# A change to a kernel

A Trainium2 kernel in raw Bass. Each change is traced through the code before it is run; then its result is given, and at the end why.

## The inputs

From the reference program:

~~~python
D_MODEL = 1024
BATCH = 1
SEQ = 256
DEPTH = 1
LRU_HEADS = 8
LRU_WIDTH = D_MODEL // 2
LRU_HEAD_DIM = LRU_WIDTH // LRU_HEADS
LRU_CONV = 4
LRU_C = 8.0
ATTN_HEADS = 8
ATTN_WIDTH = D_MODEL // 2
HEAD_DIM = ATTN_WIDTH // ATTN_HEADS
MIX_WIDTH = LRU_WIDTH + ATTN_WIDTH
IN_WIDTH = 2 * LRU_WIDTH + 3 * ATTN_WIDTH
MOBA_BLOCK = 256
MOBA_TOPK = 3
Q_CHUNK = 32
D_FF = 2816
FFN_CONV = 3
EPS = 1e-6
kernel_name = 'hybrid_rglru_moba_convffn'
_drawn_inputs = setup_inputs
def setup_inputs(seed: int = 0) -> dict:
    key = jax.random.key(seed)
    ks = jax.random.split(key, 24)
    f32 = jnp.float32
    def nrm(k, shape, scale):
        return jax.random.normal(k, shape, f32) * scale
    def gain(k, n):
        return 1.0 + 0.05 * jax.random.normal(k, (DEPTH, n), f32)
    u = jax.random.uniform(ks[11], (DEPTH, LRU_WIDTH), f32, 0.9, 0.999)
    a_base = u ** (1.0 / LRU_C)
    return {
        'x': nrm(ks[0], (BATCH, SEQ, D_MODEL), 1.0),
        'mix_norm_g': gain(ks[1], D_MODEL),
        'w_in': nrm(ks[2], (DEPTH, D_MODEL, IN_WIDTH), D_MODEL ** -0.5),
        'lru_conv_w': nrm(ks[3], (DEPTH, LRU_CONV, LRU_WIDTH), LRU_CONV ** -0.5),
        'lru_conv_b': nrm(ks[4], (DEPTH, LRU_WIDTH), 0.02),
        'lru_w_a': nrm(ks[5], (DEPTH, LRU_HEADS, LRU_HEAD_DIM, LRU_HEAD_DIM), LRU_HEAD_DIM ** -0.5),
        'lru_b_a': nrm(ks[6], (DEPTH, LRU_WIDTH), 0.02),
        'lru_w_i': nrm(ks[7], (DEPTH, LRU_HEADS, LRU_HEAD_DIM, LRU_HEAD_DIM), LRU_HEAD_DIM ** -0.5),
        'lru_b_i': nrm(ks[8], (DEPTH, LRU_WIDTH), 0.02),
        'lru_lambda': jnp.log(a_base) - jnp.log1p(-a_base),
        'q_norm_g': gain(ks[9], HEAD_DIM),
        'k_norm_g': gain(ks[10], HEAD_DIM),
        'lru_out_g': gain(ks[12], LRU_WIDTH),
        'attn_out_g': gain(ks[13], ATTN_WIDTH),
        'w_out': nrm(ks[14], (DEPTH, MIX_WIDTH, D_MODEL), MIX_WIDTH ** -0.5),
        'ffn_norm_g': gain(ks[15], D_MODEL),
        'w_up': nrm(ks[16], (DEPTH, D_MODEL, 2 * D_FF), D_MODEL ** -0.5),
        'ffn_conv_w': nrm(ks[17], (DEPTH, FFN_CONV, 2 * D_FF), FFN_CONV ** -0.5),
        'ffn_conv_b': nrm(ks[18], (DEPTH, 2 * D_FF), 0.02),
        'w_down': nrm(ks[19], (DEPTH, D_FF, D_MODEL), D_FF ** -0.5),
    }
def setup_inputs(seed=0):
    import zlib
    import numpy as np
    out = dict(_drawn_inputs(seed))
    spreads = {}
    factors = {'lru_b_a': 21.553, 'lru_b_i': 8.0, 'ffn_conv_b': 4.836}
    for name, (base, spread) in spreads.items():
        noise = np.random.default_rng([zlib.crc32(name.encode()), seed]).standard_normal(out[name].shape)
        drawn = base * np.exp(spread * noise) if base else spread * noise
        out[name] = jnp.asarray(drawn.astype(out[name].dtype))
    for name, factor in factors.items():
        out[name] = (out[name] * factor).astype(out[name].dtype)
    return out
~~~

## The kernel

This version passes the check below. Parts that the changes do not touch are left out, as marked.

~~~python
from contextlib import ExitStack
import concourse.bass as bass
from concourse import mybir
F32 = mybir.dt.float32
F32R = mybir.dt.float32r
ACT = mybir.ActivationFunctionType
ALU = mybir.AluOpType
AX_X = mybir.AxisListType.X
P = 128
HALF = P // 2
D_MODEL = 1024
SEQ = 256
LRU_WIDTH = 512
LRU_HEADS = 8
LRU_HEAD_DIM = LRU_WIDTH // LRU_HEADS
LRU_CONV = 4
LRU_C = 8.0
ATTN_WIDTH = 512
HEADS = 8
HEAD_DIM = ATTN_WIDTH // HEADS
D_FF = 2816
FFN_CONV = 3
EPS = 1e-6
KC = D_MODEL // P
TT = SEQ // P
LC = LRU_WIDTH // P
STEPS = D_FF // P
UNIT = 1024
RAW = 6
RING = 6
WARM_UP = 11
F_CUT = 384
POOL_HEADS = 4
MASKED = -3.0e38
KEYS = [P, 2 * P]
KEY_AT = [0, P]
SCORES = sum(KEYS)
U_Q, U_K, U_X, U_Y, U_V, U_O = 0, 4, 8, 12, 16, 20
VECTOR_HI = (1, 0, 2, 17, 18, 20, 21, 19, 22, 31)
VECTOR_AHEAD = (20, 21, 22, 31)
U_FFN = 28
U_SPARE = U_FFN + 2
LOOP_STEPS = 4
PASSES = (STEPS - 2) // LOOP_STEPS
LOOP_UNITS = 3 * LOOP_STEPS
LAG = 2
PEELED = LAG + LOOP_STEPS
U_LAST = U_FFN + 3 * STEPS - 1
UNITS = U_LAST + 1
DMAS = UNITS // 2
assert LRU_WIDTH == ATTN_WIDTH
assert (STEPS - 2) % LOOP_STEPS == 0 and LOOP_UNITS % RING == 0 and LOOP_UNITS == 2 * RAW and UNITS % 2 == 0
def up_units(s):
    at = U_FFN + max(3 * s - 1, 0)
    return at, at + 1
def down_unit(s):
    return U_LAST if s == STEPS - 1 else U_FFN + 3 * s + 4
CONSUMED = list(range(U_FFN))
# ... lines 59 to 61 left out
USED = {u: n + 1 for n, u in enumerate(CONSUMED)}
assert sorted(USED) == list(range(UNITS))
HI_ORDER = ((0, 2), (0, 3), (1, 0), (1, 1), (1, 2), (1, 3), (0, 4), (0, 5), (1, 4), (1, 5),
            (0, 6), (0, 7), (1, 6), (1, 7))
LO_ORDER = ((0, 2), (0, 3), (1, 0), (1, 1), (1, 2), (1, 3), (0, 4), (1, 4), (0, 5), (1, 5),
            (0, 6), (1, 6), (0, 7), (1, 7))
LO_UNITS = (1, 0)
MIX_G, CONV_W, CONV_B, B_A, B_I, LAMBDA = 0, 8, 24, 28, 32, 36
LRU_G, ATTN_G, FFN_G, Q_G, K_G = 40, 44, 48, 56, 57
FFN_W, FFN_B = 58, 58 + FFN_CONV * 2 * STEPS
N_PAR = FFN_B + 2 * STEPS
def build_layer(nc, x, stream, params, gates, out):
    with ExitStack() as ctx:
        def sb(name, shape, dt=F32):
            return ctx.enter_context(nc.sbuf_tensor(name, shape, dt))
        def sem(name):
            return ctx.enter_context(nc.semaphore(name))
        bank = [ctx.enter_context(nc.psum_tensor(f"bank{b}", [P, 512], F32)) for b in range(8)]
# ... lines 80 to 92 left out
        ygate = sb("ygate", [P, LC, SEQ])
# ... lines 94 to 107 left out
        def flat(t):
            return t[:, :, :].rearrange("p c t -> p (c t)")
        prob_home = (*((flat(qk_tok), SCORES * j) for j in range(5)),
                     (flat(v_tok), 0), (flat(p_T), 7 * SCORES), (flat(v_tok), SCORES))
        probs = [tile[:, at:at + SCORES] for tile, at in prob_home]
# ... lines 113 to 146 left out
        hi_done, lo_done, unit_used = sem("hi_done"), sem("lo_done"), sem("unit_used")
# ... lines 148 to 156 left out
        gates_done, gates_read = sem("gates_done"), sem("gates_read")
# ... lines 158 to 167 left out
        scores, shifted, probs_done = sem("scores"), sem("shifted"), sem("probs_done")
# ... lines 169 to 178 left out
        tap_g, tap_v, prod_done, act_hi_done = sem("tap_g"), sem("tap_v"), sem("prod_done"), sem("act_hi_done")
        cross_out, joined_g, joined_v = sem("cross_out"), sem("joined_g"), sem("joined_v")
        chain = sem("chain")
        pool_chain = sem("pool_chain")
        down_done, final = sem("down_done"), sem("final")
        last_added = sem("last_added")
        def raw_unit(u):
            return raw[(u // 2) % RAW][:, UNIT * (u % 2):UNIT * (u % 2 + 1)]
        def hi_tile(u):
            return w_spare if u == U_SPARE else w_hi[u % RING]
        def by_chunk(tile):
            return tile[:, :].rearrange("p (kc n) -> p kc n", kc=KC)
        def up_bank(s, which):
            return bank[(0, 1, 6, 7)[2 * (s % 2) + which]]
        Q_ACC, K_ACC, X_ACC = bank[0:2], bank[2:4], bank[4:8]
        Y_ACC, V_ACC = bank[2:4], bank[4:6]
        QK_T = bank[0:4]
        S_BANK, P_BANK = (*bank[0:4], *bank[0:2], *bank[4:6]), (*bank[6:8], *bank[0:2])
        OUT_SUM, A_ACC = bank[5][:, 0:2 * TT], (bank[4], bank[2])
        Y_PIECES = ((0, slice(0, 512), bank[0][:, 0:512]), (0, slice(512, 1024), bank[1][:, 0:512]),
                    (1, slice(0, 512), bank[6][:, 0:512]), (1, slice(512, 1024), bank[7][:, 0:512]))
        A_PIECES = ((0, slice(0, 512), bank[2][:, 0:512]), (0, slice(512, 1024), bank[3][:, 0:512]),
                    (1, slice(0, 512), bank[4][:, 0:512]), (1, slice(512, 768), bank[5][:, 0:256]),
                    (1, slice(768, 1024), bank[7][:, 0:256]))
        DOWN = (bank[4], bank[5], bank[2], bank[3])
        END_PIECES = ((0, slice(0, 512), DOWN[0][:, 0:512]), (0, slice(512, 1024), DOWN[1][:, 0:512]),
                      (1, slice(0, 512), DOWN[2][:, 0:512]), (1, slice(512, 768), DOWN[3][:, 0:256]),
                      (1, slice(768, 1024), bank[1][:, 0:256]))
        def hi_count(u):
            return u + 1 - sum(v <= u for v in VECTOR_HI)
        def lo_count(u):
            return LO_UNITS.index(u) + 1 if u in LO_UNITS else u + 1
        def x_at(m, kc):
            tile, at = (bank[2 + kc % 4], kc // 4) if m == 0 else (bank[6 + kc // 4], kc % 4)
            return tile[:, P * at:P * (at + 1)]
        GATE_ORDER = (0, 2, 1, 3)
        def gate_acc(g, c):
            at = SEQ * (1 - c // 2)
            return X_ACC[2 * (c % 2) + g][:, at:at + SEQ]
        def f_at(m, kc):
            return bank[((2, 3, 6, 4), (2, 3, 4, 5))[m][kc % 4]][:, P * (kc // 4):P * (kc // 4 + 1)]
        def a_at(c):
            return A_ACC[c // 2][:, SEQ * (c % 2):SEQ * (c % 2 + 1)]
        def slope(h):
            return 2.0 ** (-8.0 * (h + 1) / HEADS)
        def at_pass(it, per, value):
            return value if it is None else it * per + value
        block = ctx.enter_context(nc.Block())
        @block.sync
        def _(sp):
            x_t = x[0].rearrange("(m p) d -> m p d", p=P)
            sp.dma_start(x_tok[:, 0, :], x_t[0]).then_inc(x_landed[0], 16)
            sp.dma_start(raw[0][:, :], stream[0]).then_inc(raw_landed[0], 16)
            sp.dma_start(x_tok[:, 1, :], x_t[1]).then_inc(x_landed[1], 16)
            sp.dma_start(par[:, :], params).then_inc(par_landed, 16)
            for n in range(1, RAW):
                sp.dma_start(raw[n][:, :], stream[n]).then_inc(raw_landed[n], 16)
            sp.wait_ge(unit_used, 2)
            def reload(n, units_split):
                sp.wait_ge(lo_done, units_split)
                if isinstance(n, int):
                    src = stream[n]
                else:
                    src = stream[bass.ds(n, 1)].rearrange("one p c -> (one p) c")
                return src
# ... lines 244 to 256 left out
        def _(pool):
# ... lines 258 to 273 left out
            pool.dma_start(w_gate.rearrange("p g c j -> p (g c j)"), gates).then_inc(gates_landed, 16)
            pool.wait_ge(dist_done, 1 + HEADS)
            for h in range(POOL_HEADS):
                pool.wait_ge(row_rec_done, h // 2 + 1)
                for m in range(TT):
                    part = probs[h][:, KEY_AT[m]:KEY_AT[m] + KEYS[m]]
                    pool.tensor_scalar(part, part, row_rec[:, h, m:m + 1], None, ALU.mult).then_inc(probs_scaled, 1)
        @block.scalar
        def _(act):
            def hi(u, it=None):
                act.wait_ge(raw_landed[(u // 2) % RAW], at_pass(it, 16, 16 * (u // 2 // RAW + 1)))
                if u >= RING and u != U_SPARE:
                    act.wait_ge(unit_used, at_pass(it, LOOP_UNITS, USED[u - RING]))
                act.activation(hi_tile(u)[:, :], raw_unit(u), ACT.Copy).then_inc(hi_done, 1)
            def his(*units):
                for u in units:
                    hi(u)
            act.wait_ge(consts, 1)
            act.activation(warm_out, eps, ACT.Sqrt).then_inc(warm, 1)
            def x_square(m, cols):
                act.wait_ge(x_landed[m], 16)
                act.activation(flat(ygate)[:, cols], x_tok[:, m, cols], ACT.Square,
                               accum_out=x_ss[:, m:m + 1]).then_inc(x_sq, 1)
            def x_root(m, bias):
                act.wait_ge(x_sq, m + 1)
                act.activation(x_rms[:, m:m + 1], x_ss[:, m:m + 1], ACT.Sqrt, bias=bias,
                               scale=1.0 / D_MODEL).then_inc(x_rms_done, 1)
            def x_scale(m):
                act.wait_ge(x_rec, m + 1)
                act.activation(x_norm[m][:, 0:F_CUT], x_tok[:, m, 0:F_CUT], ACT.Copy,
                               scale=x_rstd[:, m:m + 1]).then_inc(x_normed[m], 1)
            def x_ready(m, kc):
                act.wait_ge(xT[m], kc % 4 + 1 if m == 0 else kc // 4 + 1)
            def plain(kc):
                x_ready(0, kc)
                act.activation(h_plain[:, kc, 0:P], x_at(0, kc), ACT.Copy,
                               scale=mix_g[:, kc:kc + 1]).then_inc(plain_done, 1)
            def h_part(m, kc):
                x_ready(m, kc)
                if m == 0 and kc >= 6:
                    act.wait_ge(hT_lo, LO_ORDER.index((0, kc - 4)) + 1)
                act.activation(h_hi[:, kc, P * m:P * (m + 1)], x_at(m, kc), ACT.Copy,
                               scale=mix_g[:, kc:kc + 1]).then_inc(hT_hi, 1)
            def plain_hi(kc):
                act.wait_ge(plain_done, 2)
                act.activation(h_hi[:, kc, 0:P], h_plain[:, kc, 0:P], ACT.Copy).then_inc(hT_hi, 1)
# ... lines 320 to 337 left out
            act.wait_ge(par_landed, 16)
            def squares(g, acc, last_unit):
                act.wait_ge(unit_used, last_unit + 1)
                if g >= 1:
                    act.wait_ge(qk_sum, g)
                act.activation(sq_tok, acc[:, :], ACT.Square).then_inc(qk_sq, 1)
            def roots(g):
                act.wait_ge(qk_sum, g + TT)
                act.activation(qk_rms[:, g:g + TT, :], qk_ss[:, g:g + TT, :], ACT.Sqrt, bias=eps,
                               scale=1.0 / HEAD_DIM).then_inc(qk_rms_done, 1)
            def conv_first(c):
                act.wait_ge(unit_used, U_X + c + 1)
                w3 = CONV_W + (LRU_CONV - 1) * LC + c
                act.activation(xc[:, c, :], X_ACC[c][:, 0:SEQ], ACT.Identity, bias=par[:, CONV_B + c:CONV_B + c + 1],
                               scale=par[:, w3:w3 + 1]).then_inc(conv_base, 1)
            def exps(h):
                act.wait_ge(shifted, h + 1)
                for m in range(TT):
                    part = slice(KEY_AT[m], KEY_AT[m] + KEYS[m])
                    act.activation(probs[h][:, part], probs[h][:, part], ACT.Exp, scale=-1.0,
                                   bias=neg_max[:, h, m:m + 1],
                                   accum_out=row_sum[:, h, m:m + 1]).then_inc(probs_done, 1)
            def p_out(h):
                act.wait_ge(pT, h + 1)
                act.activation(p_T[:, h, :], P_BANK[h % 4][:, 0:SCORES], ACT.Copy).then_inc(pT_read, 1)
            squares(0, Q_ACC[0], U_K - 1)
            squares(1, Q_ACC[1], U_K - 1)
# ... lines 365 to 389 left out
            for n, c in enumerate(GATE_ORDER):
                act.wait_ge(gates_done, 2 * (n // 2) + 2)
                act.activation(gate_r[:, c, :], gate_acc(0, c), ACT.Sigmoid, bias=par[:, B_A + c:B_A + c + 1])
                for rows, swapped in ((slice(0, HALF), slice(HALF, P)), (slice(HALF, P), slice(0, HALF))):
                    ins = act.activation(gate_i[rows, c, :], gate_acc(1, c)[swapped, :], ACT.Sigmoid,
                                         bias=par[rows, B_I + c:B_I + c + 1])
                ins.then_inc(gates_read, 1)
            act.wait_ge(log_c_done, 1)
            act.wait_ge(gates_read, LC)
            for c in range(LC):
                act.activation(decay[:, c, :], gate_r[:, c, :], ACT.Exp, scale=log_c[:, c:c + 1])
                act.activation(tanh_a[:, c, :], gate_r[:, c, :], ACT.Tanh,
                               scale=log_c[:, c:c + 1]).then_inc(decay_done, 1)
                p_out(c)
            act.wait_ge(decay_done, LC)
            act.activation(flat(gate_r), flat(decay), ACT.Square).then_inc(a2_done, 1)
            for h in range(4, HEADS):
                exps(h)
            act.wait_ge(one_m_a2, 1)
            act.activation(flat(tanh_a), flat(tanh_a), ACT.Sqrt, scale=-1.0).then_inc(root_done, 1)
            for j in range(2):
                act.wait_ge(unit_used, U_Y + 2 * j + 2)
                act.activation(ygate[:, 2 * j:2 * j + 2, :], Y_ACC[j][:, :].rearrange("p (c t) -> p c t", c=2),
                               ACT.Gelu_apprx_tanh).then_inc(ygate_done, 1)
            for h in range(4, HEADS):
                p_out(h)
            def y_to_hi(c):
                act.activation(mix_hi[:, c, :], ygate[:, c, :], ACT.Copy,
                               scale=par[:, LRU_G + c:LRU_G + c + 1]).then_inc(y_hi, 1)
            def v_out(m):
                if m == 0:
                    act.wait_ge(v_half, 1)
                else:
                    act.wait_ge(unit_used, U_O)
                act.activation(v_tok[:, m, :], V_ACC[m][:, :], ACT.Copy).then_inc(v_ready, 1)
            v_out(0)
            v_out(1)
            act.wait_ge(y_done, 1)
            y_to_hi(0)
            y_to_hi(1)
            act.activation(y_sq, flat(ygate), ACT.Square).then_inc(y_sq_done, 1)
            y_to_hi(2)
            y_to_hi(3)
# ... lines 433 to 443 left out
            def f_square(i):
                m, cols, _ = A_PIECES[i]
                act.wait_ge(x2_done, i + 1)
                if i:
                    act.wait_ge(f_sq, i)
                act.activation(sq_tok[:, 0:cols.stop - cols.start], x_tok[:, m, cols], ACT.Square,
                               accum_out=f_ss[:, i:i + 1]).then_inc(f_sq, 1)
            def f_norm(m):
                last = (1, len(A_PIECES) - 1)[m]
                act.wait_ge(f_added, (1, 3)[m])
                act.wait_ge(f_sq, last + 1)
                act.activation(f_rms[:, m:m + 1], f_ss[:, last:last + 1], ACT.Sqrt, bias=f_sum[:, m:m + 1],
                               scale=1.0 / D_MODEL).then_inc(f_rms_done, 1)
                act.wait_ge(f_rec, m + 1)
                act.activation(x_norm[m][:, 0:F_CUT], x_tok[:, m, 0:F_CUT], ACT.Copy,
                               scale=f_rstd[:, m:m + 1]).then_inc(f_normed, 1)
            def f_part(m, kc):
                tok = slice(P * m, P * (m + 1))
                act.wait_ge(fT, 4 * m + kc % 4 + 1)
                if kc >= 4:
                    act.wait_ge(fT_lo, KC * m + kc - 4 + 1)
                act.activation(h_hi[:, kc, tok], f_at(m, kc), ACT.Copy,
                               scale=par[:, FFN_G + kc:FFN_G + kc + 1]).then_inc(fT_hi, 1)
# ... lines 467 to 478 left out
            def ffn_cross(s, which, it=None):
                act.wait_ge(unit_used, at_pass(it, LOOP_UNITS, USED[up_units(s)[which]]))
                act.activation(cross[which][s % 2], up_bank(s, which)[:, SEQ:2 * SEQ], ACT.Copy).then_inc(cross_out, 1)
            def ffn_base(s, which, it=None):
                act.wait_ge((joined_g, joined_v)[which], at_pass(it, LOOP_STEPS, s + 1))
                if s >= 2:
                    act.wait_ge(prod_done, at_pass(it, LOOP_STEPS, s - 1))
                col = at_pass(it, LOOP_STEPS, s + which * STEPS)
                act.activation((conv_g, conv_v)[which][s % 2], joined[which][s % 2], ACT.Identity,
                               bias=par[:, bass.ds(col + FFN_B, 1)],
                               scale=par[:, bass.ds(col + (FFN_W + 4 * STEPS), 1)]).then_inc(up_base, 1)
            def ffn_gelu(s, it=None):
                act.wait_ge(conv_g_done, at_pass(it, LOOP_STEPS, s + 1))
                act.activation(gelu_g[s % 2], conv_g[s % 2], ACT.Gelu_apprx_tanh).then_inc(gelu_done, 1)
            def ffn_act_hi(s, it=None):
                act.wait_ge(prod_done, at_pass(it, LOOP_STEPS, s + 1))
                if s >= 2:
                    act.wait_ge(unit_used, at_pass(it, LOOP_UNITS, USED[down_unit(s - 2)]))
                act.activation(act_hi[:, s % 2, :], prod[s % 2], ACT.Copy).then_inc(act_hi_done, 1)
            def ffn_step(t, it=None):
                g, v = up_units(t)
                if t > LAG:
                    hi(down_unit(t - LAG), it)
                    hi(g, it)
                ffn_cross(t - 1, 0, it)
                hi(v, it)
                ffn_cross(t - 1, 1, it)
                ffn_base(t - 1, 0, it)
                ffn_act_hi(t - 2, it)
                ffn_base(t - 1, 1, it)
                ffn_gelu(t - 1, it)
# ... lines 510 to 531 left out
        def _(dve):
            links = [0]
            def link(ins):
                links[0] += 1
                ins.then_inc(chain, 1)
                dve.wait_ge(chain, links[0])
            def hi(u):
                dve.wait_ge(raw_landed[(u // 2) % RAW], 16 * (u // 2 // RAW + 1))
                if u >= RING:
                    dve.wait_ge(unit_used, u - RING + 1)
                dve.tensor_copy(w_hi[u % RING][:, :], raw_unit(u)).then_inc(own_hi, 1)
            def lo(u, it=None):
                if u in VECTOR_HI:
                    if u >= RING and u not in VECTOR_AHEAD:
                        hi(u)
                    dve.wait_ge(own_hi, VECTOR_HI.index(u) + 1)
                else:
                    dve.wait_ge(hi_done, at_pass(it, LOOP_UNITS, hi_count(u)))
                if u == U_SPARE:
                    dve.wait_ge(unit_used, USED[u - RING])
                dve.tensor_tensor(w_lo[u % RING][:, :], raw_unit(u), hi_tile(u)[:, :].bitcast(F32),
                                  ALU.subtract).then_inc(lo_done, 1)
            def los(*units):
                for u in units:
                    lo(u)
            def x_reciprocal(m):
                dve.wait_ge(x_rms_done, m + 1)
                dve.reciprocal(x_rstd[:, m:m + 1], x_rms[:, m:m + 1]).then_inc(x_rec, 1)
            def x_scale(m):
                dve.wait_ge(x_rec, m + 1)
                dve.tensor_scalar(x_norm[m][:, F_CUT:D_MODEL], x_tok[:, m, F_CUT:D_MODEL], x_rstd[:, m:m + 1], None,
                                  ALU.mult).then_inc(x_normed[m], 1)
            def x_square(m):
                dve.wait_ge(x_landed[m], 16)
                half = x_tok[:, m, 0:512]
                link(dve.tensor_tensor_reduce(flat(tanh_a)[:, 0:512], half, half, 1.0, 0.0, ALU.mult,
                                              ALU.add, x_part))
                dve.tensor_scalar(x_mean, x_part, 1.0 / D_MODEL, EPS, ALU.mult, ALU.add).then_inc(x_mean_done, 1)
            def h_part(m, kc):
                done = HI_ORDER.index((m, kc)) + 1
                dve.wait_ge(hT_hi, done if m == 0 else HI_ORDER.index((1, 4 * (kc // 4) + 3)) + 1)
                tok = slice(P * m, P * (m + 1))
                dve.scalar_tensor_tensor(h_lo[:, kc, tok], x_at(m, kc), mix_g[:, kc:kc + 1],
                                         h_hi[:, kc, tok].bitcast(F32), ALU.mult, ALU.subtract).then_inc(hT_lo, 1)
            def plain_lo(kc):
                dve.wait_ge(hT_hi, len(HI_ORDER) + kc + 1)
                dve.tensor_tensor(h_lo[:, kc, 0:P], h_plain[:, kc, 0:P], h_hi[:, kc, 0:P].bitcast(F32),
                                  ALU.subtract).then_inc(hT_lo, 1)
# ... lines 580 to 601 left out
            plain_lo(1)
            dve.wait_ge(dist_done, 1 + HEADS)
            dve.wait_ge(par_landed, 16)
            dve.tensor_scalar(q_scale, q_scale, par[:, Q_G:Q_G + 1], None, ALU.mult).then_inc(q_scale_done, 1)
            los(4, 5, 6, 7, 8)
            def head_sums(g):
                dve.wait_ge(qk_sq, g + 1)
                dve.tensor_reduce(qk_ss[:, g, :], sq_tok.rearrange("p (h d) -> p h d", h=HEADS), AX_X,
                                  ALU.add).then_inc(qk_sum, 1)
            def head_norms(g, acc):
                dve.wait_ge(qk_rms_done, g // TT + 1)
                link(dve.reciprocal(qk_rstd[:, g:g + TT, :], qk_rms[:, g:g + TT, :]))
                for m in range(TT):
                    dve.tensor_tensor(qk_tok[:, g + m, :].rearrange("p (h d) -> p h d", h=HEADS),
                                      acc[m][:, :].rearrange("p (h d) -> p h d", h=HEADS),
                                      qk_rstd[:, g + m, :].unsqueeze(2).to_broadcast([P, HEADS, HEAD_DIM]),
                                      ALU.mult).then_inc(qk_norm, 1)
            def conv_rest(c):
                dve.wait_ge(conv_base, c + 1)
                for back in range(1, LRU_CONV):
                    col = CONV_W + (LRU_CONV - 1 - back) * LC + c
                    tap = dve.scalar_tensor_tensor(xc[:, c, back:SEQ], X_ACC[c][:, 0:SEQ - back],
                                                   par[:, col:col + 1], xc[:, c, back:SEQ], ALU.mult, ALU.add)
                    if back < LRU_CONV - 1:
                        link(tap)
                tap.then_inc(conv_done, 1)
            def shift(h):
                dve.wait_ge(scores, h + 1)
                if h == 0:
                    dve.wait_ge(dist_done, 1)
                for m in range(TT):
                    part = slice(KEY_AT[m], KEY_AT[m] + KEYS[m])
                    ins = dve.tensor_tensor_reduce(probs[h][:, part], S_BANK[h][:, part],
                                                   neg_dist[:, 2 * P - KEYS[m]:2 * P], -slope(h), 3.4e38, ALU.add,
                                                   ALU.min, neg_max[:, h, m:m + 1])
                ins.then_inc(shifted, 1)
            def row_reciprocals(h):
                dve.wait_ge(probs_done, TT * (h + 2))
                dve.reciprocal(row_rec[:, h:h + 2, :], row_sum[:, h:h + 2, :]).then_inc(row_rec_done, 1)
            def row_scale(h):
                dve.wait_ge(probs_done, TT * (h + 1))
                link(dve.reciprocal(row_rec[:, h, :], row_sum[:, h, :]))
                for m in range(TT):
                    part = probs[h][:, KEY_AT[m]:KEY_AT[m] + KEYS[m]]
                    dve.tensor_scalar(part, part, row_rec[:, h, m:m + 1], None, ALU.mult).then_inc(vector_scaled, 1)
            head_sums(0)
            head_sums(1)
            head_norms(0, Q_ACC)
# ... lines 650 to 681 left out
            shift(7)
            dve.wait_ge(gates_read, LC)
            dve.wait_ge(conv_done, LC)
            dve.tensor_tensor(flat(gate_i), flat(gate_i), flat(xc), ALU.mult).then_inc(lru_in, 1)
# ... lines 686 to 704 left out
            dve.wait_ge(scan_done, LC)
            dve.tensor_tensor(flat(ygate), flat(tanh_a), flat(ygate), ALU.mult).then_inc(y_done, 1)
            los(20)
            def y_to_lo(c):
                dve.wait_ge(y_hi, c + 1)
                dve.scalar_tensor_tensor(mix_lo[:, c, :], ygate[:, c, :], par[:, LRU_G + c:LRU_G + c + 1],
                                         mix_hi[:, c, :].bitcast(F32), ALU.mult, ALU.subtract).then_inc(mix_ready, 1)
            def chunk_sums(pairs, sums, sq, done):
                link(dve.tensor_tensor(pairs, sq[:, 0:512], sq[:, 512:1024], ALU.add))
                dve.tensor_tensor(sums, pairs[:, 0:SEQ], pairs[:, SEQ:2 * SEQ], ALU.add).then_inc(done, 1)
# ... lines 715 to 725 left out
            for c in range(LC):
                dve.wait_ge(a_hi, 2 if c < 2 else LC)
                dve.scalar_tensor_tensor(mix_lo[:, LC + c, :], a_at(c), par[:, ATTN_G + c:ATTN_G + c + 1],
                                         mix_hi[:, LC + c, :].bitcast(F32), ALU.mult, ALU.subtract).then_inc(mix_ready, 1)
# ... lines 730 to 733 left out
            def y_add(i):
                m, cols, acc = Y_PIECES[i]
                if i == len(Y_PIECES) - 1:
                    dve.wait_ge(unit_used, U_O + LC)
                else:
                    dve.wait_ge(wy_done, i + 1)
                dve.scalar_tensor_tensor(x_tok[:, m, cols], acc, y_rstd[:, m:m + 1], x_tok[:, m, cols],
                                         ALU.mult, ALU.add).then_inc(y_added, 1)
# ... lines 742 to 745 left out
            def f_add(i):
                m, cols, acc = A_PIECES[i]
                if i == len(A_PIECES) - 1:
                    dve.wait_ge(unit_used, U_FFN)
                else:
                    dve.wait_ge(wout_done, i + 1)
                dve.scalar_tensor_tensor(x_tok[:, m, cols], acc, a_rstd[:, m:m + 1], x_tok[:, m, cols],
                                         ALU.mult, ALU.add).then_inc(x2_done, 1)
            def f_mean(i):
                m = A_PIECES[i][0]
                dve.wait_ge(f_sq, i + 1)
                if i in (0, 2):
                    dve.tensor_scalar(f_sum[:, m:m + 1], f_ss[:, i:i + 1], 1.0 / D_MODEL, EPS, ALU.mult,
                                      ALU.add).then_inc(f_added, 1)
                else:
                    dve.wait_ge(f_added, 2)
                    dve.scalar_tensor_tensor(f_sum[:, m:m + 1], f_ss[:, i:i + 1], 1.0 / D_MODEL, f_sum[:, m:m + 1],
                                             ALU.mult, ALU.add).then_inc(f_added, 1)
            def f_norm(m):
                dve.wait_ge(f_rms_done, m + 1)
                dve.reciprocal(f_rstd[:, m:m + 1], f_rms[:, m:m + 1]).then_inc(f_rec, 1)
                dve.wait_ge(f_rec, m + 1)
                dve.tensor_scalar(x_norm[m][:, F_CUT:D_MODEL], x_tok[:, m, F_CUT:D_MODEL], f_rstd[:, m:m + 1], None,
                                  ALU.mult).then_inc(f_normed, 1)
            def f_part(m, kc):
                tok = slice(P * m, P * (m + 1))
                dve.wait_ge(fT_hi, KC * m + kc + 1)
                dve.scalar_tensor_tensor(h_lo[:, kc, tok], f_at(m, kc), par[:, FFN_G + kc:FFN_G + kc + 1],
                                         h_hi[:, kc, tok].bitcast(F32), ALU.mult, ALU.subtract).then_inc(fT_lo, 1)
# ... lines 775 to 792 left out
            def ffn_join(s, which, it=None):
                dve.wait_ge(cross_out, at_pass(it, 2 * LOOP_STEPS, 2 * s + which + 1))
                dve.tensor_tensor(joined[which][s % 2], up_bank(s, which)[:, 0:SEQ], cross[which][s % 2],
                                  ALU.add).then_inc((joined_g, joined_v)[which], 1)
            def ffn_taps(s, which, tapped, done, it=None):
                dve.wait_ge(up_base, at_pass(it, 2 * LOOP_STEPS, 2 * s + which + 1))
                acc, col = (conv_g, conv_v)[which][s % 2], at_pass(it, LOOP_STEPS, s + which * STEPS)
                dve.scalar_tensor_tensor(acc[:, 1:SEQ], joined[which][s % 2][:, 0:SEQ - 1],
                                         par[:, bass.ds(col + (FFN_W + 2 * STEPS), 1)], acc[:, 1:SEQ],
                                         ALU.mult, ALU.add).then_inc(tapped, 1)
                dve.wait_ge(tapped, at_pass(it, LOOP_STEPS, s + 1))
                dve.scalar_tensor_tensor(acc[:, 2:SEQ], joined[which][s % 2][:, 0:SEQ - 2],
                                         par[:, bass.ds(col + FFN_W, 1)], acc[:, 2:SEQ],
                                         ALU.mult, ALU.add).then_inc(done, 1)
            def ffn_prod(s, it=None):
                count = at_pass(it, LOOP_STEPS, s + 1)
                dve.wait_ge(gelu_done, count)
                dve.wait_ge(conv_v_done, count)
                dve.tensor_tensor(prod[s % 2], gelu_g[s % 2], conv_v[s % 2], ALU.mult).then_inc(prod_done, 1)
            def ffn_act_lo(s, it=None):
                dve.wait_ge(act_hi_done, at_pass(it, LOOP_STEPS, s + 1))
                dve.tensor_tensor(act_lo[:, s % 2, :], prod[s % 2], act_hi[:, s % 2, :].bitcast(F32),
                                  ALU.subtract).then_inc(act_ready, 1)
            def ffn_step(t, it=None):
                g, v = up_units(t)
                if t > LAG:
                    lo(down_unit(t - LAG), it)
                    lo(g, it)
                ffn_join(t - 1, 0, it)
                lo(v, it)
                ffn_join(t - 1, 1, it)
                ffn_taps(t - 1, 0, tap_g, conv_g_done, it)
                ffn_act_lo(t - 2, it)
                ffn_taps(t - 1, 1, tap_v, conv_v_done, it)
                ffn_prod(t - 1, it)
# ... lines 828 to 847 left out
            ffn_act_lo(STEPS - 1)
            dve.wait_ge(unit_used, USED[down_unit(STEPS - 3)])
            last = x_tok[:, TT - 1, 768:1024]
            dve.tensor_tensor(last, last, DOWN[3][:, 256:512], ALU.add).then_inc(last_added, 1)
            for i, (m, cols, acc) in enumerate(END_PIECES):
                dve.wait_ge(down_done, i + 1)
                if i == len(END_PIECES) - 1:
                    dve.wait_ge(last_added, 1)
                dve.tensor_tensor(x_tok[:, m, cols], x_tok[:, m, cols], acc, ALU.add).then_inc(final, 1)
        @block.tensor
        def _(pe):
            def three(acc, lhs_hi, lhs_lo, rhs_hi, rhs_lo, first, last, lo_ready=None, resumed=False):
                pe.matmul(acc, lhs_hi, rhs_hi, start=first, stop=False, skip_group_check=resumed)
                pe.matmul(acc, lhs_hi, rhs_lo, start=False, stop=False, skip_group_check=resumed)
                if lo_ready is not None:
                    pe.wait_ge(*lo_ready)
                return pe.matmul(acc, lhs_lo, rhs_hi, start=False, stop=last, skip_group_check=resumed)
            def split(u, it=None):
                pe.wait_ge(lo_done, at_pass(it, LOOP_UNITS, lo_count(u)))
            def cols_unit(u, acc, it=None, h_ready=None):
                split(u, it)
                whi, wlo = by_chunk(w_hi[u % RING]), by_chunk(w_lo[u % RING])
                for kc in range(KC):
                    if h_ready is not None:
                        pe.wait_ge(h_ready, KC + kc + 1)
                    ins = three(acc, whi[:, kc, :], wlo[:, kc, :], h_hi[:, kc, :], h_lo[:, kc, :],
                                kc == 0, kc == KC - 1)
                ins.then_inc(unit_used, 1)
            def rows_product(u, kc, m, banks):
                cols, tok = slice(512 * (kc % 2), 512 * (kc % 2 + 1)), slice(P * m, P * (m + 1))
                return three(banks[m][:, :], h_hi[:, kc, tok], h_lo[:, kc, tok],
                             w_hi[u % RING][:, cols], w_lo[u % RING][:, cols], kc == 0, kc == KC - 1)
            def first_product(m, kc):
                u, cols, tok = kc // 2, slice(512 * (kc % 2), 512 * (kc % 2 + 1)), slice(P * m, P * (m + 1))
                pe.wait_ge(own_hi, VECTOR_HI.index(u) + 1)
                pe.wait_ge(hT_hi, HI_ORDER.index((m, kc)) + 1)
                pe.matmul(Q_ACC[m][:, :], h_hi[:, kc, tok], w_hi[u][:, cols], start=False, stop=False)
                split(u)
                pe.matmul(Q_ACC[m][:, :], h_hi[:, kc, tok], w_lo[u][:, cols], start=False, stop=False)
                pe.wait_ge(hT_lo, LO_ORDER.index((m, kc)) + 1)
                return pe.matmul(Q_ACC[m][:, :], h_lo[:, kc, tok], w_hi[u][:, cols], start=False, stop=False)
            def rows_unit(u, first_unit, banks):
                split(u)
                for kc in (2 * (u - first_unit), 2 * (u - first_unit) + 1):
                    for m in range(TT):
                        ins = rows_product(u, kc, m, banks)
                ins.then_inc(unit_used, 1)
            def q_plain(kc):
                pe.wait_ge(raw_landed[0], 16)
                pe.wait_ge(plain_done, kc + 1)
                return pe.matmul(Q_ACC[0][:, :], h_plain[:, kc, 0:P],
                                 raw_unit(0)[:, 512 * kc:512 * (kc + 1)], start=kc == 0, stop=False)
            def q_part(m, kc, h_part, w_part, first=False, last=False):
                cols, tok, at = slice(512 * (kc % 2), 512 * (kc % 2 + 1)), slice(P * m, P * (m + 1)), kc // 2
                return pe.matmul(Q_ACC[m][:, :], h_part[:, kc, tok], w_part[at][:, cols], start=first, stop=last)
# ... lines 903 to 918 left out
            def down_like(u, banks, m, n, lhs_hi, lhs_lo, first, last, lo_ready):
                tok = slice(P * m, P * (m + 1))
                return three(banks[2 * m + n][:, :], lhs_hi[:, tok], lhs_lo[:, tok],
                             w_hi[u % RING][:, 512 * n:512 * (n + 1)], w_lo[u % RING][:, 512 * n:512 * (n + 1)],
                             first, last, lo_ready, 2 * m + n == 3)
            def warm_up(products, tile):
                for _ in range(products):
                    pe.matmul(tile[:, 0:P], ones[:, :], ones[:, :], start=True, stop=True)
# ... lines 927 to 929 left out
            def transpose_x(m):
                pe.wait_ge(x_normed[m], 2)
                for group in (((0, 4), (1, 5), (2, 6), (3, 7)), (range(0, 4), range(4, 8)))[m]:
                    for kc in group:
                        ins = pe.transpose(x_at(m, kc), x_norm[m][:, P * kc:P * (kc + 1)], ident[:, :])
                    ins.then_inc(xT[m], 1)
            transpose_x(0)
            q_plain(0)
            q_plain(1)
            first_product(0, 2)
            first_product(0, 3)
            transpose_x(1)
            q_by_kind(((1, 0), (1, 1), (1, 2), (1, 3))).then_inc(unit_used, 2)
            for u in (2, 3):
                q_by_kind(((0, 2 * u), (0, 2 * u + 1), (1, 2 * u), (1, 2 * u + 1))).then_inc(unit_used, 1)
            pe.wait_ge(hT_lo, len(LO_ORDER) + 2)
            def transpose_qk(c):
                for g in range(2 * TT):
                    ins = pe.transpose(QK_T[c][:, P * g:P * (g + 1)], qk_tok[:, g, P * c:P * (c + 1)], ident[:, :])
                ins.then_inc(qkT, 1)
            def score_part(h, m):
                c, rows_h = h // 2, slice(HEAD_DIM * (h % 2), HEAD_DIM * (h % 2 + 1))
                return pe.matmul(S_BANK[h][:, KEY_AT[m]:KEY_AT[m] + KEYS[m]],
                                 q_T[rows_h, c, P * m:P * (m + 1)], k_T[rows_h, c, 0:KEYS[m]],
                                 start=True, stop=True)
            def score_pair(h):
                if h == 0:
                    pe.wait_ge(qkT_read, LC)
                elif h == 4:
                    pe.wait_ge(shifted, 2)
                elif h == 6:
                    pe.wait_ge(gates_read, 2)
                for m in range(TT):
                    for j in range(2):
                        ins = score_part(h + j, m)
                        if m == TT - 1:
                            ins.then_inc(scores, 1)
            def transpose_p(h):
                if h < POOL_HEADS:
                    pe.wait_ge(probs_scaled, TT * (h + 1))
                else:
                    pe.wait_ge(vector_scaled, TT * (h - POOL_HEADS + 1))
                if h == 0:
                    pe.wait_ge(gates_read, LC)
                if h == 2:
                    pe.wait_ge(shifted, 6)
                if h >= 4:
                    pe.wait_ge(pT_read, h - 3)
                for b in range(SCORES // P):
                    ins = pe.transpose(P_BANK[h % 4][:, P * b:P * (b + 1)], probs[h][:, P * b:P * (b + 1)],
                                       ident[:, :])
                ins.then_inc(pT, 1)
            def gates_product(c):
                pe.wait_ge(conv_done, LC)
                even, odd = slice(0, HALF), slice(HALF, P)
                for g, rows, cols in ((0, even, even), (1, odd, even), (1, even, odd), (0, odd, odd)):
                    ins = pe.matmul(gate_acc(g, c)[cols, :], w_gate[rows, g, c, rows], xc[rows, c, :], start=True,
                                    stop=True)
                ins.then_inc(gates_done, 1)
            def y_unit(c):
                cols_unit(U_Y + c, Y_ACC[c // 2][:, SEQ * (c % 2):SEQ * (c % 2 + 1)])
            pe.wait_ge(hi_done, hi_count(U_K))
            for kc in range(2):
                for m in range(TT):
                    cols, tok = slice(512 * kc, 512 * (kc + 1)), slice(P * m, P * (m + 1))
                    pe.matmul(K_ACC[m][:, :], h_hi[:, kc, tok], w_hi[U_K][:, cols], start=kc == 0, stop=False)
            split(U_K)
            for kc in range(2):
                for m in range(TT):
                    cols, tok = slice(512 * kc, 512 * (kc + 1)), slice(P * m, P * (m + 1))
                    pe.matmul(K_ACC[m][:, :], h_hi[:, kc, tok], w_lo[U_K][:, cols], start=False, stop=False)
                    ins = pe.matmul(K_ACC[m][:, :], h_lo[:, kc, tok], w_hi[U_K][:, cols], start=False, stop=False)
            ins.then_inc(unit_used, 1)
            for j in range(1, 4):
                rows_unit(U_K + j, U_K, K_ACC)
            cols_unit(U_X, X_ACC[0][:, 0:SEQ])
            cols_unit(U_X + 1, X_ACC[1][:, 0:SEQ])
            pe.wait_ge(qk_norm, 2 * TT)
            for c in range(LC):
                transpose_qk(c)
            cols_unit(U_X + 2, X_ACC[2][:, 0:SEQ])
            score_pair(0)
            score_pair(2)
            cols_unit(U_X + 3, X_ACC[3][:, 0:SEQ])
            pe.wait_ge(shifted, 4)
            y_unit(0)
            pe.wait_ge(gates_landed, 16)
            for c in GATE_ORDER:
                gates_product(c)
            y_unit(1)
            score_pair(4)
            score_pair(6)
            y_unit(2)
            for h in range(4):
                transpose_p(h)
            y_unit(3)
            pe.wait_ge(shifted, HEADS)
            rows_unit(U_V, U_V, V_ACC)
            rows_unit(U_V + 1, U_V, V_ACC)
            for h in range(4, HEADS):
                transpose_p(h)
            rows_unit(U_V + 2, U_V, V_ACC)
            split(U_V + 3)
            for m in range(TT):
                for k in range(2):
                    kc, cols, tok = KC - 2 + k, slice(512 * k, 512 * (k + 1)), slice(P * m, P * (m + 1))
                    at = (U_V + 3) % RING
                    ins = three(V_ACC[m][:, :], h_hi[:, kc, tok], h_lo[:, kc, tok],
                                w_hi[at][:, cols], w_lo[at][:, cols], False, k == 1)
                ins.then_inc((v_half, unit_used)[m], 1)
            def out_sums():
                pe.wait_ge(y_chunks, 1)
                pe.wait_ge(a_chunks, 1)
                for n, squares in enumerate((y_sq_sum, a_sq_sum)):
                    for m in range(TT):
                        ins = pe.matmul(OUT_SUM[:, TT * n + m:TT * n + m + 1], squares[:, P * m:P * (m + 1)],
                                        ones[:, 0:1], start=True, stop=True)
                ins.then_inc(out_sum, 1)
            def out_piece(u, piece, first, last):
                kc, (m, cols, acc) = u - U_O, piece
                tok = slice(P * m, P * (m + 1))
                pe.wait_ge(mix_ready, kc + 1)
                return three(acc, mix_hi[:, kc, tok], mix_lo[:, kc, tok], w_hi[u % RING][:, cols],
                             w_lo[u % RING][:, cols], kc == first, kc == last)
            def y_piece(u, i):
                return out_piece(u, Y_PIECES[i], 0, LC - 1)
            def a_piece(u, i):
                return out_piece(u, A_PIECES[i], LC, KC - 1)
            def attend(h, m):
                half, v_head = slice(HEAD_DIM * (h % 2), HEAD_DIM * (h % 2 + 1)), slice(HEAD_DIM * h, HEAD_DIM * (h + 1))
                queries, at = slice(P * m, SEQ), KEY_AT[m] if m == 0 else 2 * P
                return pe.matmul(a_at(h // 2)[half, queries], v_tok[:, m, v_head], p_T[:, h, at:at + SEQ - P * m],
                                 start=m == 0 and h // 2 % 2 == 0, stop=m == TT - 1, skip_group_check=True)
            pe.wait_ge(pT_read, HEADS)
            pe.wait_ge(v_ready, 1)
            for h in range(HEADS):
                attend(h, 0)
            pe.wait_ge(v_ready, TT)
            for h in range(HEADS):
                ins = attend(h, 1)
                if h % 4 == 3:
                    ins.then_inc(o_done, 1)
            pe.wait_ge(shifted, HEADS)
            for j in range(LC):
                if j == LC - 1:
# ... lines 1075 to 1077 left out
                for i in range(len(Y_PIECES)):
                    ins = y_piece(u, i)
                    if j == LC - 1 and i < len(Y_PIECES) - 1:
                        ins.then_inc(wy_done, 1)
                ins.then_inc(unit_used, 1)
            pe.wait_ge(mix_ready, KC)
            pe.wait_ge(out_rms_done, 1)
            def transpose_f(m):
                pe.wait_ge(f_normed, 2 * m + 2)
                for group in ((0, 4), (1, 5), (2, 6), (3, 7)):
                    if group == (3, 7):
                        pe.wait_ge(x2_done, 3 if m == 0 else 4)
                    for k in group:
                        ins = pe.transpose(f_at(m, k), x_norm[m][:, P * k:P * (k + 1)], ident[:, :])
                    ins.then_inc(fT, 1)
# ... lines 1093 to 1098 left out
            for i in range(2, len(A_PIECES)):
                for j in range(LC, KC):
# ... lines 1101 to 1103 left out
                    if i == len(A_PIECES) - 1:
                        ins.then_inc(unit_used, 1)
                if i < len(A_PIECES) - 1:
                    ins.then_inc(wout_done, 1)
# ... lines 1108 to 1115 left out
                def high(kc):
                    pe.wait_ge(fT_lo, KC * m + kc + 1)
                    pe.matmul(out, whi[:, kc, :], h_both[:, kc, :, tok], start=m == 0 and kc == 0, stop=False,
                              skip_group_check=True)
                return high
            def early_low(s, which):
                u = up_units(s)[which]
                wlo, acc = by_chunk(w_lo[u % RING]), up_bank(s, which)
                split(u)
                for kc in range(KC):
                    ins = pe.matmul(acc[:, 0:SEQ], wlo[:, kc, :], h_hi[:, kc, :], start=False, stop=kc == KC - 1,
                                    skip_group_check=True)
                ins.then_inc(unit_used, 1)
            gate0, value0 = early_high(0, 0, 0), early_high(0, 1, 0)
            for chunks in (range(6), (6, 7)):
# ... lines 1131 to 1152 left out
            def ffn_up(s, it=None):
                for which, u in enumerate(up_units(s)):
# ... lines 1155 to 1162 left out
                    for kc in range(KC):
                        ins = pe.matmul(acc[:, 0:SEQ], wlo[:, kc, :], h_hi[:, kc, :], start=False, stop=kc == KC - 1)
                    ins.then_inc(unit_used, 1)
            def ffn_down(s, it=None):
                u = down_unit(s)
                split(u, it)
                pe.wait_ge(act_ready, at_pass(it, LOOP_STEPS, s + 1))
                for m in range(TT):
                    for n in range(2):
                        ins = down_like(u, DOWN, m, n, act_hi[:, s % 2, :], act_lo[:, s % 2, :],
                                        s == 0, 2 * m + n == 3, None)
                ins.then_inc(unit_used, 1)
            def ffn_end():
                def product(i, s, first=False):
                    m, cols, acc = END_PIECES[i]
                    tok, u = slice(P * m, P * (m + 1)), down_unit(s)
                    return three(acc, act_hi[:, s % 2, tok], act_lo[:, s % 2, tok], w_hi[u % RING][:, cols],
                                 w_lo[u % RING][:, cols], first, s == STEPS - 1,
                                 (act_ready, STEPS) if s == STEPS - 1 else None, i == 3)
# ... lines 1182 to 1203 left out
    def by_channels(w, col, width, n):
        part = w[:, col:col + width].reshape(KC, P, n, P)
        return part.transpose(2, 1, 0, 3).reshape(n, P, UNIT)
    def by_rows(w, n):
        per = UNIT // w.shape[1]
        return w.reshape(n, per, P, w.shape[1]).transpose(0, 2, 1, 3).reshape(n, P, UNIT)
# ... lines 1210 to 1217 left out
    units = np.concatenate([
        by_rows(w_in[:, 1024:1536], 4),
        by_rows(w_in[:, 1536:2048], 4),
        by_channels(w_in, 0, LRU_WIDTH, LC),
        by_channels(w_in, LRU_WIDTH, LRU_WIDTH, LC),
        by_rows(w_in[:, 2048:2560], 4),
# ... lines 1224 to 1237 left out
def kernel(**inputs):
# ... lines 1239 to 1244 left out
    for name, a in lay_out({k: _np.asarray(a) for k, a in inputs.items()}, _np).items():
        a = _np.ascontiguousarray(a)
        arrays[f"in_{name}_dram"] = a
        args.append(nc.dram_tensor(f"in_{name}_dram", a.shape, _mybir.dt.from_np(a.dtype), kind="ExternalInput").ap())
    args.append(nc.dram_tensor("out_0_dram", (1, SEQ, D_MODEL), _mybir.dt.float32, kind="ExternalOutput").ap())
# ... lines 1250 to 1253 left out
~~~

## The check

Each version is built for the chip and then run in the instruction-level simulator with its race detector on. The run must end, and the outputs must be finite and agree with the reference within bounds. A version can fail by a data race, a semaphore race, a deadlock, NaN or inf, wrong values, a read of memory that it has not written, or a refusal by the build. The simulator fills memory that was never written with NaN and refuses most reads of bytes that still belong to an earlier tile.

## Change 1, to the kernel above

~~~diff
--- before.py
+++ after.py
@@ -191,9 +191,11 @@
         def up_bank(s, which):
             return bank[(0, 1, 6, 7)[2 * (s % 2) + which]]
         Q_ACC, K_ACC, X_ACC = bank[0:2], bank[2:4], bank[4:8]
-        Y_ACC, V_ACC = bank[2:4], bank[4:6]
+        Y_ACC = (bank[2][:, 0:SEQ], bank[4][:, 0:SEQ], bank[4][:, SEQ:2 * SEQ], bank[2][:, SEQ:2 * SEQ])
+        Y_PAIRS = ((slice(1, 3), bank[4], U_Y + 3), (slice(0, 4, 3), bank[2], U_Y + 4))
+        V_ACC = (bank[5], bank[3])
         QK_T = bank[0:4]
-        S_BANK, P_BANK = (*bank[0:4], *bank[0:2], *bank[4:6]), (*bank[6:8], *bank[0:2])
+        P_BANK = (*bank[6:8], *bank[0:2])
         OUT_SUM, A_ACC = bank[5][:, 0:2 * TT], (bank[4], bank[2])
         Y_PIECES = ((0, slice(0, 512), bank[0][:, 0:512]), (0, slice(512, 1024), bank[1][:, 0:512]),
                     (1, slice(0, 512), bank[6][:, 0:512]), (1, slice(512, 1024), bank[7][:, 0:512]))
@@ -217,6 +219,12 @@
             return X_ACC[2 * (c % 2) + g][:, at:at + SEQ]
         def f_at(m, kc):
             return bank[((2, 3, 6, 4), (2, 3, 4, 5))[m][kc % 4]][:, P * (kc // 4):P * (kc // 4 + 1)]
+        def s_at(h, m):
+            at = KEY_AT[m]
+            if h == 7:
+                at = (SCORES, SEQ)[m]
+            s_bank = bank[h % 4] if h < 6 else (bank[3] if h == 6 else bank[1 + m])
+            return s_bank[:, at:at + KEYS[m]]
         def a_at(c):
             return A_ACC[c // 2][:, SEQ * (c % 2):SEQ * (c % 2 + 1)]
         def slope(h):
@@ -408,8 +416,9 @@
             act.wait_ge(one_m_a2, 1)
             act.activation(flat(tanh_a), flat(tanh_a), ACT.Sqrt, scale=-1.0).then_inc(root_done, 1)
             for j in range(2):
-                act.wait_ge(unit_used, U_Y + 2 * j + 2)
-                act.activation(ygate[:, 2 * j:2 * j + 2, :], Y_ACC[j][:, :].rearrange("p (c t) -> p c t", c=2),
+                chunks, acc, units = Y_PAIRS[j]
+                act.wait_ge(unit_used, units)
+                act.activation(ygate[:, chunks, :], acc[:, :].rearrange("p (c t) -> p c t", c=2),
                                ACT.Gelu_apprx_tanh).then_inc(ygate_done, 1)
             for h in range(4, HEADS):
                 p_out(h)
@@ -626,12 +635,12 @@
                         link(tap)
                 tap.then_inc(conv_done, 1)
             def shift(h):
-                dve.wait_ge(scores, h + 1)
+                dve.wait_ge(scores, HEADS if h == 5 else h + 1)
                 if h == 0:
                     dve.wait_ge(dist_done, 1)
                 for m in range(TT):
                     part = slice(KEY_AT[m], KEY_AT[m] + KEYS[m])
-                    ins = dve.tensor_tensor_reduce(probs[h][:, part], S_BANK[h][:, part],
+                    ins = dve.tensor_tensor_reduce(probs[h][:, part], s_at(h, m),
                                                    neg_dist[:, 2 * P - KEYS[m]:2 * P], -slope(h), 3.4e38, ALU.add,
                                                    ALU.min, neg_max[:, h, m:m + 1])
                 ins.then_inc(shifted, 1)
@@ -949,7 +958,7 @@
                 ins.then_inc(qkT, 1)
             def score_part(h, m):
                 c, rows_h = h // 2, slice(HEAD_DIM * (h % 2), HEAD_DIM * (h % 2 + 1))
-                return pe.matmul(S_BANK[h][:, KEY_AT[m]:KEY_AT[m] + KEYS[m]],
+                return pe.matmul(s_at(h, m),
                                  q_T[rows_h, c, P * m:P * (m + 1)], k_T[rows_h, c, 0:KEYS[m]],
                                  start=True, stop=True)
             def score_pair(h):
@@ -958,7 +967,7 @@
                 elif h == 4:
                     pe.wait_ge(shifted, 2)
                 elif h == 6:
-                    pe.wait_ge(gates_read, 2)
+                    pe.wait_ge(shifted, 4)
                 for m in range(TT):
                     for j in range(2):
                         ins = score_part(h + j, m)
@@ -972,7 +981,9 @@
                 if h == 0:
                     pe.wait_ge(gates_read, LC)
                 if h == 2:
-                    pe.wait_ge(shifted, 6)
+                    pe.wait_ge(shifted, 5)
+                if h == 3:
+                    pe.wait_ge(shifted, HEADS)
                 if h >= 4:
                     pe.wait_ge(pT_read, h - 3)
                 for b in range(SCORES // P):
@@ -987,7 +998,7 @@
                                     stop=True)
                 ins.then_inc(gates_done, 1)
             def y_unit(c):
-                cols_unit(U_Y + c, Y_ACC[c // 2][:, SEQ * (c % 2):SEQ * (c % 2 + 1)])
+                cols_unit(U_Y + c, Y_ACC[c])
             pe.wait_ge(hi_done, hi_count(U_K))
             for kc in range(2):
                 for m in range(TT):
@@ -1016,9 +1027,10 @@
             pe.wait_ge(gates_landed, 16)
             for c in GATE_ORDER:
                 gates_product(c)
-            y_unit(1)
             score_pair(4)
             score_pair(6)
+            pe.wait_ge(gates_read, 2)
+            y_unit(1)
             y_unit(2)
             for h in range(4):
                 transpose_p(h)
~~~

### Trace

**Step 1. Hunks in order.**
- Bank names: `Y_ACC` becomes four pieces: Y0 bank2[0:256], Y1 bank4[0:256], Y2 bank4[256:512], Y3 bank2[256:512]. `Y_PAIRS` is added. `V_ACC` becomes banks 5 and 3. `S_BANK` goes.
- `s_at`: heads 0-3 in banks 0-3, 4 in bank 0, 5 in bank 1, 6 in bank 3; head 7 in bank1[384:512] and bank2[256:512].
- ACT gelu: new chunks, banks and `unit_used` values.
- `shift`: head 5 waits for `scores` 8; the operand is `s_at`.
- `score_part`: output is `s_at`.
- `score_pair(6)`: `gates_read` 2 becomes `shifted` 4.
- `transpose_p`: head 2 waits for `shifted` 5, head 3 for 8.
- `y_unit`: uses `Y_ACC[c]`.
- PE order: pairs 4 and 6, then `gates_read` 2, then Y1 and Y2.

**Step 2. Shapes of the new operands.** `SCORES` is 384, `KEYS` is [128, 256]. Head 7 gets 384:512 for m=0 and 256:512 for m=1, each inside its 512-column bank. Other heads keep 0:128 and 128:384. The DVE shift has one PSUM tensor (`s_at`) and one SBUF tensor (`neg_dist`), which keeps the Trainium skill's limit of one PSUM input (PSUM page). `slice(0, 4, 3)` names chunks 0 and 3, so `ygate[:, chunks, :]` is [128, 2, 256], equal to the regrouped bank. Its later dims step only along the free dimension.

**Step 3. Are the score banks free when written?** Pair 4 waits for `shifted` 2, so banks 0 and 1 have been read for heads 0 and 1. Pair 6 writes bank 3 (old reader head 3), bank1[384:512], bank3[128:384] and bank2[256:512] (old reader head 2). `pe.wait_ge(shifted, 4)` closes heads 2 and 3. Bank 1 meanwhile holds head 5: can DVE read it while head 7 is written into the same bank? `dve.wait_ge(scores, HEADS if h == 5 else h + 1)` holds shift 5 until all eight increments. Shift 4 may run beside pair 6, but reads only bank 0, which pair 6 never writes.

**Step 4. Row tiles in one bank.** Even heads use rows 0:64 and odd heads 64:128. Bank 0 gets head 4, bank 1 heads 5 and 7 (both odd), bank 3 head 6, bank 2 head 7 alone. No bank receives concurrent writes from two small row tiles of the two pairs. Bank 2 earlier gets Y0, whose products span all 128 rows, with gates and pair 4 issued between. The Trainium skill has matmuls start and complete in program order.

**Step 5. Does head 7 damage Y0?** Y0 ends its group at kc=7 before the gates. Head 7's `start=True` clears the `has_written` bits of bank 2, not the data, and writes only 256:512. Nothing accumulates onto Y0 again. Y3's first product also starts, overwrites 256:512 and leaves 0:256. Likewise Y1 is complete before Y2 starts in bank 4. Head 7 in bank 1 clears bits under head 5's finished scores only.

**Step 6. Y1 and Y2 against the gates.** For c=0 `gate_acc` is banks 4 and 5 at 256, for c=2 banks 4 and 5 at 0; c=1 and c=3 use banks 6 and 7. The order is 0, 2, 1, 3, so `gates_read` 2 means the c=0 and c=2 sigmoids are done; ACT is strict FIFO and the increment sits on the last of each group. `pe.wait_ge(gates_read, 2)` stands before Y1. While Y1 and Y2 run, ACT reads only banks 6 and 7, and DVE reads banks 0-3. No overlap.

**Step 7. Y3, transposes and V against the shifts.** Transposes 0 and 1 write banks 6 and 7 after `gates_read` 4. Transpose 2 writes bank 0, last read by shift 4: `shifted` 5. Transpose 3 writes bank 1, read by shifts 5 and 7: `shifted` 8. Y3 into bank2[256:512] follows that wait in PE order, so shift 7's read of bank 2 is over. V0 writes bank 5 (gates gone) and bank 3 (head 6, gone by `shifted` 8).

**Step 8. Gelu counts.** Units U_Y..U_Y+3 are 12..15, and `unit_used` reaches 13, 14, 15, 16 after Y0, Y1, Y2, Y3. Pair j=0 reads bank 4 = [Y1 | Y2] at U_Y+3 = 15 into chunks 1 and 2. Pair j=1 reads bank 2 = [Y0 | Y3] at 16 into chunks 0 and 3. While j=0 reads, PE never writes bank 4.

**Step 9. Next writers of the moved banks.** `attend` writes bank 4 (chunks 0, 1) and bank 2 (chunks 2, 3). It waits for `pT_read` 8; ACT issues `p_out(4..7)` after both gelus and is strict FIFO. `v_ready` 1 follows too. V banks: `v_out(0)` reads bank 5 after `v_half` while PE writes bank 3. `v_out(1)` reads bank 3 at `unit_used` U_O = 20. `OUT_SUM` in bank 5 and the A pieces in bank 3 come after PE's `v_ready` 2.

**Step 10. Can the new waits form a cycle?** Shift 5 needs pair 6; pair 6 needs shifts 0-3 only. Y1 now sits behind both pairs and `gates_read` 2. What needs `unit_used` 14? `hi(19)`, which is in `VECTOR_HI`, so ACT never waits for it before the gates. `gates_read` needs `gates_done` and ACT's earlier work, not shifts above 3 on the printed lines. Thus `hi(19)` on DVE, even ahead of a shift, cannot block the scores or gates.

**Step 11. The tighter wait at transpose 3.** `shifted` 8 now stands before Y3 as well. A cycle would need DVE to wait before shift 7 for Y3 (`unit_used` 16, as in `hi(21)`) or for ACT work after `p_out(3)`. `hi(20)` needs 15, which comes before the transposes, so it is harmless. ACT prints no `hi` between the gates and `v_out(1)`. `lru_in` and the later chain come after the printed `shift(7)`. The placing of `hi(21)` is in left-out lines (650 to 681 or 686 to 704); nothing printed puts it before `shift(7)`.

**Step 12. Other users.** Printed uses of `S_BANK`, `Y_ACC` and `V_ACC` are all converted or fit: `v_out` indexes by m, `rows_unit` by m. The DVE wait for `ygate_done` is in left-out lines and its count of two increments is unchanged; the product with `ygate` takes both together.

**Step 13. Weighing.** No fault follows from a printed line. The riskiest new access is head 7's write into bank 1 beside head 5's unread scores, closed by shift 5's wait for `scores` 8, with Y3 over head 7's half of bank 2 closed by `shifted` 8. The remaining risk is a deadlock through an unseen DVE wait before `shift(7)`. The forecast is that the version passes.

Verdict before the run: it passes the check (chance of passing: 82 in 100).

### Result

The version passed the check. It also gave the right result on a Trainium2 chip.

## Why change 1 passed

A near version failed with a data race:

~~~text
PsumBankConflict: PSUM bank conflict (core 0): DVE READ(bank1) and the earlier PE WRITE(bank1) both use PSUM bank 1, partitions 0-31, and nothing orders them: the earlier instruction is PE instruction #285 and engine DVE is only synchronized with PE instructions through #283.
Prior Instruction I-2027 :  PE Matmult out=[dt.float32@bank1_set+384:[[512, 128], [1, 128]]] in=[dt.float32@k_T_set+66304:[[1024, 64], [1, 128]], dt.float32@q_T_set+66304:[[1024, 64], [1, 128]]] start_tensor_calc=True stop_tensor_calc=True tile_size=(64, 128) tile_position=(64, 0) 
[cut]
~~~

From that version to this one:

~~~diff
--- before.py
+++ after.py
@@ -636,5 +636,5 @@
                 tap.then_inc(conv_done, 1)
             def shift(h):
-                dve.wait_ge(scores, h + 1)
+                dve.wait_ge(scores, HEADS if h == 5 else h + 1)
                 if h == 0:
                     dve.wait_ge(dist_done, 1)
~~~

The easiest place to break is bank 1, which holds head 5's scores in columns 0:384 and head 7's first part in 384:512. Pair 6 waits only for `shifted` 4, so PE may write head 7 while head 5 is still unread. The line that keeps it right is `dve.wait_ge(scores, HEADS if h == 5 else h + 1)`: the DVE reads head 5 only after all eight score increments, when both matmuls of head 7 are done.

The near version has `h + 1`, so shift 5 goes at `scores` 6. Its message names the PE write: `bank1_set+384`, 128 columns, row tile 64, which is head 7's m=0 matmul, #285. DVE is synchronized only through #283. That fits the last matmul of pair 4, since head 6's m=0 matmul stands between. The DVE instruction is cut off and is likely shift 5.

The rule comes from the message and the Trainium skill's PSUM page alike: two engines may not use one bank and quadrant together, even at disjoint columns. The other reader of bank 1, shift 7, already waits for `scores` 8. Shift 4 may overlap pair 6, but it reads bank 0, which that pair does not write.

The trace in hindsight. The forecast was right. Step 3 decided it: it found head 5 and head 7 sharing bank 1 and closed the pair with the wait for `scores` 8.

Step 10 is false in "even ahead of a shift, cannot block the scores or gates". `hi(19)` waits for `unit_used` 14, which needs Y1, and `pe.wait_ge(shifted, 4)` stands before Y0; ahead of any of shifts 0 to 3 it would deadlock. The claim holds only after shift 3 and after the last `conv_rest`, since `gates_product` stands before Y1 and waits for `conv_done` from the DVE.

Step 11 left the place of `hi(21)` open, and step 12 the wait for `ygate_done`, both in left-out lines. Step 9's order for `OUT_SUM` rests on an unprinted call. The pass settles them for the simulator; the chip run shows a right result.

To carry over. When a change packs a later matmul output into free columns of a PSUM bank that another engine still has to read, check that the reader waits for that later matmul, or the matmul for the reader. Disjoint columns of one bank do not separate two engines.
